# A change to a kernel

A Trainium2 kernel in Tile for eight cores. Each change is traced through the code before it is run; then its result is given, and at the end why.

## The inputs

From the reference program:

~~~python
D_MODEL = 1024
BATCH = 1
SEQ = 512
DEPTH = 2
N_MIXERS = 2
N_A = (DEPTH + 1) // 2
N_B = DEPTH // 2
D_FF = 2816
LRU_WIDTH = D_MODEL
LRU_HEADS = 16
LRU_HEAD_DIM = LRU_WIDTH // LRU_HEADS
LRU_C = 8.0
CONV_WIDTH = 4
SG_WIDTH = D_MODEL
SG_HEADS = 8
SG_HEAD_DIM = SG_WIDTH // SG_HEADS
CHUNK = 128
NORM_EPS = 1e-6
kernel_name = "hybrid_rglru_chunked_gmlp_macaron"
_drawn_inputs = setup_float32
def setup_float32(seed: int = 0) -> dict:
    key = jax.random.key(0)
    ks = jax.random.split(key, 32)
    f32 = jnp.float32
    def nrm(k, shape, fan_in):
        return jax.random.normal(k, shape, f32) * (fan_in ** -0.5)
    def gain(k, shape):
        return 1.0 + 0.05 * jax.random.normal(k, shape, f32)
    def small(k, shape):
        return 0.01 * jax.random.normal(k, shape, f32)
    x = jax.random.normal(ks[0], (BATCH, SEQ, D_MODEL), f32)
    a0 = jax.random.uniform(ks[14], (N_A, LRU_WIDTH), f32, 0.9, 0.999)
    p0 = a0 ** (1.0 / LRU_C)
    rec_lambda = jnp.log(p0) - jnp.log1p(-p0)
    return {
        "x": x,
        "ffn1_norm": gain(ks[1], (DEPTH, D_MODEL)),
        "ffn1_w_in": nrm(ks[2], (DEPTH, D_MODEL, 2 * D_FF), D_MODEL),
        "ffn1_w_out": nrm(ks[3], (DEPTH, D_FF, D_MODEL), D_FF),
        "mix_norm": gain(ks[4], (DEPTH, D_MODEL)),
        "ffn2_norm": gain(ks[5], (DEPTH, D_MODEL)),
        "ffn2_w_in": nrm(ks[6], (DEPTH, D_MODEL, 2 * D_FF), D_MODEL),
        "ffn2_w_out": nrm(ks[7], (DEPTH, D_FF, D_MODEL), D_FF),
        "rec_w_in": nrm(ks[8], (N_A, D_MODEL, 2 * LRU_WIDTH), D_MODEL),
        "rec_conv_w": nrm(ks[9], (N_A, CONV_WIDTH, LRU_WIDTH), CONV_WIDTH),
        "rec_conv_b": small(ks[10], (N_A, LRU_WIDTH)),
        "rec_gate_a_w": nrm(ks[11], (N_A, LRU_HEADS, LRU_HEAD_DIM, LRU_HEAD_DIM), LRU_HEAD_DIM),
        "rec_gate_a_b": small(ks[12], (N_A, LRU_HEADS, LRU_HEAD_DIM)),
        "rec_gate_x_w": nrm(ks[13], (N_A, LRU_HEADS, LRU_HEAD_DIM, LRU_HEAD_DIM), LRU_HEAD_DIM),
        "rec_gate_x_b": small(ks[15], (N_A, LRU_HEADS, LRU_HEAD_DIM)),
        "rec_lambda": rec_lambda,
        "rec_w_out": nrm(ks[16], (N_A, LRU_WIDTH, D_MODEL), LRU_WIDTH),
        "sg_w_in": nrm(ks[17], (N_B, D_MODEL, 2 * SG_WIDTH), D_MODEL),
        "sg_v_norm": gain(ks[18], (N_B, SG_WIDTH)),
        "sg_w_s": nrm(ks[19], (N_B, SG_HEADS, CHUNK, CHUNK), CHUNK),
        "sg_b_s": 1.0 + 0.1 * jax.random.normal(ks[20], (N_B, SG_HEADS, CHUNK), f32),
        "sg_w_out": nrm(ks[21], (N_B, SG_WIDTH, D_MODEL), SG_WIDTH),
        "final_norm": gain(ks[22], (D_MODEL,)),
    }
def setup_float32(seed=0):
    import zlib
    import numpy as np
    out = dict(_drawn_inputs(seed))
    spreads = {}
    factors = {'rec_gate_a_b': 48.25, 'rec_gate_x_b': 32.603, 'sg_v_norm': 3.62}
    for name, (base, spread) in spreads.items():
        noise = np.random.default_rng([zlib.crc32(name.encode()), seed]).standard_normal(out[name].shape)
        drawn = base * np.exp(spread * noise) if base else spread * noise
        out[name] = __import__('jax').numpy.asarray(drawn.astype(out[name].dtype))
    for name, factor in factors.items():
        out[name] = (out[name] * factor).astype(out[name].dtype)
    return out
def setup_inputs():
    return {k: jnp.asarray(v).astype(jnp.bfloat16) for k, v in setup_float32(0).items()}
~~~

## The kernel

This version passes the check below.

~~~python
from concourse import mybir
import concourse.bass as bass
from concourse.masks import make_identity
BF = mybir.dt.bfloat16
F32 = mybir.dt.float32
I32 = mybir.dt.int32
ALU = mybir.AluOpType
ACTF = mybir.ActivationFunctionType
AX = mybir.AxisListType
NCH = 4
T = 128
D = 1024
KT = 8
FF = 352
EPS = 1e-6
NS = 6
MAGIC = 1597463007.0
GROUP = [list(range(8))]
ALL = ("core_a", "core_b", "hbm")
def input_shard_spec():
    return {
        "ffn1_w_out": (None, ALL, None),
        "ffn2_w_out": (None, ALL, None),
        "rec_conv_w": (None, None, ALL),
        "rec_conv_b": (None, ALL),
        "rec_gate_a_w": (None, ALL, None, None),
        "rec_gate_a_b": (None, ALL, None),
        "rec_gate_x_w": (None, ALL, None, None),
        "rec_gate_x_b": (None, ALL, None),
        "rec_lambda": (None, ALL),
        "rec_w_out": (None, ALL, None),
        "sg_v_norm": (None, ALL),
        "sg_w_s": (None, ALL, None, None),
        "sg_b_s": (None, ALL, None),
        "sg_w_out": (None, ALL, None),
    }
class Buf:
    def __init__(self, pool, tag, shape, dt, bufs):
        self.pool, self.tag, self.shape, self.dt, self.bufs = pool, tag, shape, dt, bufs
        self.t = None
        self.users = 0
        self.taken = False
    def __getitem__(self, k):
        return self.t[k]
class Op:
    __slots__ = ("eng", "dur", "fn", "deps", "lat", "key", "bufs", "end", "n", "succ", "ready", "idx", "tail")
class Plan:
    SAME = {"PE": 0.0, "ACT": 0.13, "DVE": 0.13, "POOL": 0.06, "SP": 0.0}
    def __init__(self):
        self.ops = []
    def op(self, eng, dur, fn, deps=(), bufs=(), lat=0.0, c=0, bonus=0.0):
        o = Op()
        o.eng, o.dur, o.fn, o.lat = eng, dur, fn, lat
        o.deps = [d for d in deps if d is not None]
        o.bufs = list(bufs)
        for b in o.bufs:
            b.users += 1
        o.key = bonus - 5.0 * c
        o.end = None
        o.succ = []
        o.idx = len(self.ops)
        self.ops.append(o)
        return o
    def _delay(self, a, b):
        if a.eng == b.eng and a.lat == 0.0:
            return self.SAME[a.eng]
        return 0.2 + a.lat
    def run(self):
        for o in self.ops:
            o.n = len(o.deps)
            o.ready = 0.0
            for d in o.deps:
                d.succ.append(o)
        for o in reversed(self.ops):
            o.tail = o.dur + max([self._delay(o, s) + s.tail for s in o.succ], default=0.0)
        cand = [o for o in self.ops if o.n == 0]
        free = {e: 0.0 for e in self.SAME}
        slots = {}
        left = {}
        releases = []
        now = 0.0
        done = 0
        events = []
        while done < len(self.ops):
            for r in [r for r in releases if r[0] <= now + 1e-9]:
                slots[r[1]] -= 1
                releases.remove(r)
            progressed = True
            while progressed:
                progressed = False
                for e in free:
                    if free[e] > now + 1e-9:
                        continue
                    best = None
                    for o in cand:
                        if o.eng != e or o.ready > now + 1e-9:
                            continue
                        need = {}
                        for b in o.bufs:
                            if not b.taken:
                                need[b.tag] = need.get(b.tag, 0) + 1
                        lim = {b.tag: b.bufs for b in o.bufs}
                        if any(slots.get(t, 0) + k > lim[t] for t, k in need.items()):
                            continue
                        if best is None or o.tail + o.key > best.tail + best.key:
                            best = o
                    if best is None:
                        continue
                    o = best
                    cand.remove(o)
                    for b in o.bufs:
                        if not b.taken:
                            b.taken = True
                            slots[b.tag] = slots.get(b.tag, 0) + 1
                            b.t = b.pool.tile(b.shape, b.dt, name=b.tag, tag=b.tag, bufs=b.bufs)
                            left[id(b)] = b.users
                    o.fn()
                    o.end = now + o.dur
                    free[e] = o.end
                    for b in o.bufs:
                        left[id(b)] -= 1
                        if left[id(b)] == 0:
                            releases.append((o.end + 0.2, b.tag))
                            events.append(o.end + 0.2)
                    events.append(o.end)
                    for s in o.succ:
                        s.n -= 1
                        t = o.end + self._delay(o, s)
                        s.ready = max(s.ready, t)
                        if s.n == 0:
                            cand.append(s)
                            events.append(s.ready)
                    done += 1
                    progressed = True
            later = [t for t in events if t > now + 1e-9]
            if not later:
                assert done == len(self.ops), "schedule stuck"
                break
            now = min(later)
            events = later
        return max(o.end + o.lat for o in self.ops)
def kernel(tc, ins, outs):
    nc = tc.nc
    out = outs[0]
    pid = nc.sync.partition_id()
    pid_act = nc.scalar.partition_id()
    with (
        tc.sbuf_pool(name="wt", bufs=1) as wp,
        tc.sbuf_pool(name="wk", bufs=1) as wk,
        tc.psum_pool(name="ps", bufs=1) as pp,
        tc.manual_schedule(),
    ):
        build(tc, nc, ins, out, pid, pid_act, wp, wk, pp)
def build(tc, nc, ins, out, pid, pid_act, wp, wk, pp):
    act_, dve, pe, pool, sp = nc.scalar, nc.vector, nc.tensor, nc.gpsimd, nc.sync
    x0 = wp.tile([128, D], BF, name="x0")
    hn0 = wp.tile([128, KT, T], BF, name="hn0")
    n1 = wp.tile([16, 128], BF, name="n1")
    prA = wp.tile([24, 128], BF, name="prA")
    prB = wp.tile([24, 128], BF, name="prB")
    xown = wp.tile([64, D], BF, name="xown")
    warm = wp.tile([128, 512], BF, name="warm")
    dummy = wp.tile([128, 1], F32, name="dummy")
    dve.memset(warm[:], 0.0)
    dve.memset(dummy[:], 0.0)
    sp.dma_start(out=x0[:], in_=ins["x"][0, 0:T, :])
    act_.dma_start(out=n1[:], in_=ins["ffn1_norm"].rearrange("l (k p) -> (l k) p", p=128))
    for c in range(NCH):
        act_.dma_start(out=xown[c * 16:(c + 1) * 16, :], in_=ins["x"][0, bass.ds(pid_act * 16 + c * T, 16), :])
    act_.activation(dummy[:], dummy[:], ACTF.Silu)
    win, wout, mwin, mwout = {}, {}, {}, {}
    for key in ("f10", "f20", "f11", "f21"):
        win[key] = wp.tile([128, KT, 2, 384], BF, name=f"wi_{key}")
        wout[key] = wp.tile([128, 3, D], BF, name=f"wo_{key}")
    for key in ("rec", "sg"):
        mwin[key] = wp.tile([128, KT, 2, 128], BF, name=f"mwi_{key}")
        mwout[key] = wp.tile([128, D], BF, name=f"mwo_{key}")
    ident = wp.tile([128, 128], BF, name="ident")
    make_identity(nc, ident[:])
    for key in ("f10", "f20", "f11", "f21"):
        dve.memset(win[key][:, :, :, FF:384], 0.0)
    paced = []
    def load(out, in_, pace=True):
        d = sp.dma_start(out=out, in_=in_)
        if pace:
            if len(paced) >= 2:
                tc.add_manual_dep(d.ins, paced[-2].ins.name, mybir.DependencyInfo(
                    mybir.DependencyClass.Sync, mybir.DependencyReason.DATA), reason="pace")
            paced.append(d)
    def load_in(key, wi, l, gu, hh, pace=True):
        src = wi[l].rearrange("(k p) f -> p k f", p=128)
        load(win[key][:, hh * 4:(hh + 1) * 4, gu, 0:FF],
             src[:, hh * 4:(hh + 1) * 4, bass.ds(pid * FF + gu * 2816, FF)], pace)
    def load_out(key, wo, l, pace=True):
        load(wout[key][:, 0:2, :], wo[l, 0:256, :].rearrange("(k p) d -> p k d", p=128), pace)
        load(wout[key][0:96, 2, :], wo[l, 256:352, :], pace)
    def load_mix(key, wi, wo):
        src = wi[0].rearrange("(k p) f -> p k f", p=128)
        for gu in range(2):
            load(mwin[key][:, :, gu, :], src[:, :, bass.ds(pid * 128 + gu * 1024, 128)])
        load(mwout[key][:], wo[0])
    def load_ffn(key, wi, wo, l, pace=True):
        for gu in range(2):
            for hh in range(2):
                load_in(key, wi, l, gu, hh, pace)
        load_out(key, wo, l, pace)
    w1i, w1o, w2i, w2o = ins["ffn1_w_in"], ins["ffn1_w_out"], ins["ffn2_w_in"], ins["ffn2_w_out"]
    load_ffn("f10", w1i, w1o, 0, False)
    load_mix("rec", ins["rec_w_in"], ins["rec_w_out"])
    load(prB[0:16, :], ins["ffn2_norm"].rearrange("l (k p) -> (l k) p", p=128))
    load(prB[16:24, :], ins["final_norm"].rearrange("(k p) -> k p", p=128))
    load_ffn("f20", w2i, w2o, 0)
    load_ffn("f11", w1i, w1o, 1)
    load_mix("sg", ins["sg_w_in"], ins["sg_w_out"])
    wsraw = wp.tile([128, 128], BF, name="wsraw")
    bs = wp.tile([1, 128], BF, name="bs")
    gv = wp.tile([128, 128], BF, name="gv")
    load(wsraw[:], ins["sg_w_s"][0, 0])
    load(bs[:], ins["sg_b_s"][0])
    load(gv[:], ins["sg_v_norm"][0:1, :].broadcast_to([128, 128]))
    load_ffn("f21", w2i, w2o, 1)
    ones = wp.tile([128, 128], BF, name="ones")
    dve.memset(ones[:], 1.0 / D)
    epst = wp.tile([128, 16], BF, name="epst")
    dve.memset(epst[:], 0.0)
    hi = 1.02519989013671875e-3
    dve.memset(epst[0:1, :], hi)
    dve.memset(epst[32:33, :], EPS * D - hi)
    gw = wp.tile([128, 256], BF, name="gw")
    dve.memset(gw[:], 0.0)
    one1 = wp.tile([1, 128], BF, name="one1")
    dve.memset(one1[:], 1.0)
    rbuf = wp.tile([128, 3 + NCH * T], BF, name="rbuf")
    dve.memset(rbuf[:, 0:3], 0.0)
    hscan = [wp.tile([128, T], F32, name=f"hs{c}") for c in range(NCH)]
    hown = [wp.tile([128, KT, 16], F32, name=f"h{c}") for c in range(NCH)]
    n1t = wp.tile([128, 16], F32, name="n1t")
    pta = wp.tile([128, 24], F32, name="pta")
    ptb = wp.tile([128, 24], F32, name="ptb")
    sp2 = wp.tile([128, 1], F32, name="sp2")
    hb = wp.tile([128, 2], F32, name="hb")
    gvh = wp.tile([128, 128], F32, name="gvh")
    wsm = wp.tile([128, 128], BF, name="wsm")
    wsT = wp.tile([128, 128], BF, name="wsT")
    cdiag = wp.tile([128, 4, 128], BF, name="cdiag")
    adst = [[wp.tile([128, 8, 128], BF, name=f"ad{s}_{c}") for c in range(NCH)] for s in range(2)]
    gdst = [[wp.tile([128, 8, 128], BF, name=f"gd{s}_{c}") for c in range(NCH)] for s in range(2)]
    odst = [gdst[(NS - 1) % 2][c][:].rearrange("p r f -> p (r f)") for c in range(NCH)]
    sdst = [wp.tile([128, 8], F32, name=f"sd_{c}") for c in range(NCH)]
    def ad(s, c):
        return adst[s % 2][c]
    def gd(s, c):
        return gdst[s % 2][c]
    shared = [t[:] for ts in adst + gdst + [sdst] for t in ts]
    with tc.collective(replica_groups=GROUP, shared_outs=shared, sems=2 * NS * NCH + 2 * NCH) as cc:
        sems = list(cc.sems)
        NROW = {"ffn1_norm": (n1t, 0), "ffn2_norm": (ptb, 0), "final_norm": (ptb, 16)}
        row = 0
        for nm, src in (
            ("mix_norm", ins["mix_norm"].rearrange("l (k p) -> (l k) p", p=128)),
            ("conv_w", ins["rec_conv_w"][0]),
            ("conv_b", ins["rec_conv_b"][:, :]),
            ("lam", ins["rec_lambda"][:, :]),
            ("ba", ins["rec_gate_a_b"].rearrange("o h d -> o (h d)")),
            ("bx", ins["rec_gate_x_b"].rearrange("o h d -> o (h d)")),
        ):
            n = src.shape[0]
            pool.dma_start(out=prA[row:row + n, :], in_=src)
            NROW[nm] = (pta, row)
            row += n
        gwr = wp.tile([128, 2, 64], BF, name="gwr")
        for i, nm in enumerate(("rec_gate_a_w", "rec_gate_x_w")):
            pool.dma_start(out=gwr[:, i, :], in_=ins[nm][0].rearrange("h i j -> (h i) j"))
        P = Plan()
        def B(tag, shape, dt=F32, bufs=2):
            return Buf(wk, tag, shape, dt, bufs)
        def PB(tag, shape, dt=F32, bufs=2):
            return Buf(pp, tag, shape, dt, bufs)
        def col(nm, i=0):
            t, r = NROW[nm]
            return t[:, r + i:r + i + 1]
        def cols8(nm, l=0):
            t, r = NROW[nm]
            return t[:, r + 8 * l:r + 8 * l + 8]
        def send(src_ap, dst_ap, **kw):
            sem = sems.pop()
            inc = cc.remote_dma_broadcast_einops(dst_ap, src_ap, remote_sem=sem, **kw)
            cc.wait_inc(sem, inc, acquire=[dst_ap])
        def rsqrt(v, dep, p, n, c, bonus, vbufs):
            cost = 0.065 + n / 960.0
            y = B("rsy0" + str(n), [p, n], I32, 3)
            o = P.op("DVE", cost, lambda: dve.tensor_scalar(y[:], v().bitcast(I32), -0.5, MAGIC, ALU.mult, ALU.add),
                     [dep], [y] + vbufs, c=c, bonus=bonus)
            yap = lambda y=y: y[:].bitcast(F32)
            yb = y
            for it in range(2):
                t, t2, yn = (B(f"rs{q}{it}_{n}", [p, n], F32, 3) for q in "abc")
                o = P.op("DVE", cost, lambda t=t, yap=yap: dve.tensor_tensor(t[:], yap(), yap(), ALU.mult),
                         [o], [t, yb], c=c, bonus=bonus)
                o = P.op("DVE", cost, lambda t=t, t2=t2: dve.scalar_tensor_tensor(t2[:], t[:], -0.5, v(), ALU.mult, ALU.mult),
                         [o], [t, t2] + vbufs, c=c, bonus=bonus)
                o = P.op("DVE", cost, lambda t2=t2, yn=yn, yap=yap: dve.scalar_tensor_tensor(
                    yn[:], t2[:], 1.5, yap(), ALU.add, ALU.mult), [o], [t2, yn, yb], c=c, bonus=bonus)
                yb = yn
                yap = lambda yn=yn: yn[:]
            return yb, o
        wm = PB("y", [128, 512])
        P.op("PE", 3.5, lambda: [pe.matmul(wm[:], warm[:, 0:128], warm[:], start=True, stop=True) for _ in range(8)], [], [wm], bonus=1000)
        np1 = PB("m", [128, 16], BF)
        o = P.op("PE", 0.1, lambda: pe.transpose(np1[:], n1[:], ident[0:16, 0:16]), [], [np1], bonus=900)
        ops_n1 = P.op("DVE", 0.1, lambda: dve.tensor_copy(n1t[:], np1[:]), [o], [np1], bonus=900)
        def load_op(t):
            return P.op("SP", 0.0, lambda: None, [], lat=t, bonus=1000)
        ld = load_op(3.2)
        junk = B("junk0", [128, D], BF, 1)
        ss, v = B("ss0", [128, 1], F32, 1), B("v0", [128, 1], F32, 1)
        dg = B("dg", [128, 128], BF, 1)
        bn = 50
        o = P.op("ACT", 0.95, lambda: act_.activation(
            junk[:], x0[:], ACTF.Square, scale=1.0 / 32.0, accum_out=ss[:]), [ld], [junk, ss], bonus=bn)
        o = P.op("DVE", 0.07, lambda: dve.tensor_scalar(v[:], ss[:], EPS, None, ALU.add), [o], [ss, v], bonus=bn)
        rs, o = rsqrt(lambda: v[:], o, 128, 1, 0, bn, [v])
        o = P.op("DVE", 0.2, lambda: dve.tensor_scalar(dg[:], ident[:], rs[:], None, ALU.mult), [o], [dg, rs], bonus=bn)
        hn_ready = []
        for half in range(2):
            xp = PB("y", [128, 4, 128])
            def mm(xp=xp, half=half):
                for k in range(4):
                    kk = half * 4 + k
                    pe.matmul(xp[:, k, :], x0[:, kk * 128:(kk + 1) * 128], dg[:], start=True, stop=True)
            om = P.op("PE", 0.3, mm, [o], [xp, dg], bonus=bn)
            if half == 0:
                oe = P.op("DVE", 0.6, lambda xp=xp: dve.tensor_tensor(
                    hn0[:, 0:4, :], xp[:], n1t[:, 0:4].unsqueeze(2).broadcast_to([128, 4, 128]), ALU.mult),
                    [om, ops_n1], [xp], bonus=bn)
            else:
                def ev(xp=xp):
                    for k in range(4):
                        act_.activation(hn0[:, 4 + k, :], xp[:, k, :], ACTF.Copy, scale=n1t[:, 4 + k:5 + k])
                oe = P.op("ACT", 0.65, ev, [om, ops_n1], [xp], bonus=bn)
            hn_ready.append(oe)
        ld = load_op(4.2)
        xo = PB("m", [128, KT, 64], BF)
        def xot():
            for k in range(KT):
                pe.transpose(xo[:, k, :], xown[:, k * 128:(k + 1) * 128], ident[0:64, 0:64])
        o = P.op("PE", 0.5, xot, [ld], [xo], bonus=30)
        res_ready = [
            P.op("DVE", 0.2, lambda c=c: dve.tensor_copy(hown[c][:], xo[:, :, c * 16:(c + 1) * 16]), [o], [xo], bonus=30, c=(c - 1) % 4)
            for c in range(NCH)
        ]
        def params(raw, dst, n, t):
            prp = PB("m", [128, 24], BF)
            o = P.op("PE", 0.1, lambda: pe.transpose(prp[:, 0:n], raw[0:n, :], ident[0:n, 0:n]), [load_op(t)], [prp], bonus=10)
            return P.op("DVE", 0.12, lambda: dve.tensor_copy(dst[:, 0:n], prp[:, 0:n]), [o], [prp], bonus=10)
        p_ready = params(prA, pta, row, 9.0)
        pB_ready = params(prB, ptb, 24, 18.0)
        def rec_params():
            act_.activation(sp2[:], col("lam"), ACTF.Softplus, scale=-1.0)
            act_.activation(dummy[:], dummy[:], ACTF.Silu)
        osp = P.op("ACT", 2.8, rec_params, [p_ready])
        def rec_params2():
            dve.tensor_scalar(sp2[:], sp2[:], 2.0, None, ALU.mult)
            dve.tensor_scalar(hb[:, 0:1], col("ba"), 0.5, None, ALU.mult)
            dve.tensor_scalar(hb[:, 1:2], col("bx"), 0.5, None, ALU.mult)
            for i in range(2):
                for h in range(2):
                    dve.tensor_copy(gw[h * 64:(h + 1) * 64, i * 128 + h * 64:i * 128 + (h + 1) * 64],
                                    gwr[h * 64:(h + 1) * 64, i, :])
            for j in range(4):
                dve.tensor_scalar(cdiag[:, j, :], ident[:], col("conv_w", j), None, ALU.mult)
        rec_ready = P.op("DVE", 1.5, rec_params2, [osp])
        ld = load_op(43.0)
        o = P.op("POOL", 0.4, lambda: pool.affine_select(
            out=wsm[:], in_=wsraw[:], pattern=[[-1, 128]], compare_op=ALU.is_ge, fill=0.0, base=0, channel_multiplier=1), [ld])
        wsp = PB("m", [128, 128], BF)
        o = P.op("PE", 0.1, lambda: pe.transpose(wsp[:], wsm[:], ident[:]), [o], [wsp])
        def sgp():
            dve.tensor_copy(wsT[:], wsp[:])
            dve.tensor_scalar(gvh[:], gv[:], 0.5, None, ALU.mult)
        sg_ready = P.op("DVE", 0.4, sgp, [o], [wsp])
        def rhs(s, c, k):
            if s == 0 and c == 0:
                return hn0[:, k, :]
            return gd(s - 1, c)[:].rearrange("p r (k t) -> p k r t", k=KT)[:, k]
        def out_proj(s, c, dep, a, acts, w, nk, scale):
            ysend = B("ysend", [128, 8, 128], BF, 3)
            evs = []
            for half in range(2):
                y = PB("y", [128, 4, 128])
                def mm(half=half, y=y):
                    for m in range(4):
                        mo = (half * 4 + m) * 128
                        for k in range(nk):
                            r = 96 if k == 2 else 128
                            lhsT = w[0:r, k, mo:mo + 128] if nk > 1 else w[:, mo:mo + 128]
                            pe.matmul(y[:, m, :], lhsT, acts(k)[0:r], start=(k == 0), stop=(k == nk - 1))
                o = P.op("PE", 4 * nk * 0.067, mm, [dep], [y, a], c=c)
                def ev(half=half, y=y):
                    yv = ysend[:].rearrange("p s (m t) -> p m s t", m=KT)
                    act_.activation(yv[:, half * 4:(half + 1) * 4], y[:].rearrange("p m (s t) -> p m s t", s=8),
                                    ACTF.Copy, scale=scale)
                evs.append(P.op("ACT", 0.48, ev, [o], [y, ysend], c=c, bonus=2))
            return P.op("POOL", 0.1, lambda: send(ysend[:], ad(s, c)[:], rearrange="R p S f -> S p R f"),
                        evs, [ysend], lat=1.5, c=c, bonus=20)
        def in_proj(s, c, deps, w, gu, m, ps, sl):
            def mm():
                for k in range(KT):
                    pe.matmul(sl(ps), w[:, k, gu, m * 128:(m + 1) * 128], rhs(s, c, k), start=(k == 0), stop=(k == KT - 1))
            return P.op("PE", KT * 0.067, mm, deps, [ps], c=c)
        def ffn(s, c, key, scale, deps):
            w = win[key]
            g = PB("g", [128, 3, 128])
            u = PB("u", [128, 3, 128])
            og = [in_proj(s, c, deps, w, 0, m, g, lambda ps, m=m: ps[:, m, :]) for m in range(3)]
            ou = [in_proj(s, c, deps + og, w, 1, m, u, lambda ps, m=m: ps[:, m, :]) for m in range(3)]
            sg = B("sgt", [128, 3, 128], F32, 2)
            a = B("act", [128, 3, 128], BF, 2)
            o = P.op("ACT", 0.4, lambda: act_.activation(sg[:], g[:], ACTF.Silu), og, [g, sg], c=c)
            o = P.op("DVE", 0.47, lambda: dve.tensor_tensor(a[:], sg[:], u[:], ALU.mult), [o] + ou, [sg, u, a], c=c, bonus=2)
            return out_proj(s, c, o, a, lambda k: a[:, k, :], wout[key], 3, scale)
        def gelu2(ps, sl, dep, nm, odt, c):
            x2, z, z2, th = (B(nm + q, [128, T]) for q in ("x2", "z", "z2", "th"))
            g2 = B(nm + "g2", [128, T], odt)
            o = P.op("ACT", 0.16, lambda: act_.activation(x2[:], sl(ps), ACTF.Square), [dep], [ps, x2], c=c)
            o = P.op("ACT", 0.2, lambda: act_.activation(z[:], x2[:], ACTF.Copy, scale=0.044715, bias=1.0), [o], [x2, z], c=c)
            o = P.op("DVE", 0.2, lambda: dve.tensor_tensor(z2[:], z[:], sl(ps), ALU.mult), [o], [z, z2, ps], c=c)
            o = P.op("ACT", 0.2, lambda: act_.activation(th[:], z2[:], ACTF.Tanh, scale=0.7978845608028654), [o], [z2, th], c=c)
            o = P.op("DVE", 0.2, lambda: dve.scalar_tensor_tensor(g2[:], th[:], 1.0, sl(ps), ALU.add, ALU.mult), [o], [th, ps, g2], c=c)
            return g2, o
        scan_dep = [None]
        def rec(s, c, deps):
            w = mwin["rec"]
            ps = PB("g", [128, 2, 128])
            opr = in_proj(s, c, deps, w, 1, 0, ps, lambda p: p[:, 1, :])
            opy = in_proj(s, c, deps + [opr], w, 0, 0, ps, lambda p: p[:, 0, :])
            off = 3 + c * T
            o = P.op("ACT", 0.16, lambda: act_.activation(rbuf[:, off:off + T], ps[:, 1, :], ACTF.Copy), [opr], [ps], c=c)
            gp = PB("u", [128, 3, 128])
            def conv():
                for j in range(4):
                    b = off - 3 + j
                    pe.matmul(gp[:, 2, :], cdiag[:, j, :], rbuf[:, b:b + T], start=(j == 0), stop=(j == 3))
            o = P.op("PE", 0.27, conv, [o, rec_ready], [gp], c=c, bonus=5)
            rcb = B("rcb", [128, T], BF)
            orc = P.op("ACT", 0.16, lambda: act_.activation(rcb[:], gp[:, 2, :], ACTF.Identity, bias=col("conv_b")), [o], [gp, rcb], c=c)
            def gates():
                for i in range(2):
                    pe.matmul(gp[:, i, :], gw[:, i * 128:(i + 1) * 128], rcb[:], start=True, stop=True)
            ogt = P.op("PE", 0.14, gates, [orc], [gp, rcb], c=c, bonus=5)
            ta, tx, tp, tpc, r1a, r1, av, y0, tx1, m1 = (B(q, [128, T]) for q in ("ta", "tx", "tp", "tpc", "r1a", "r1", "av", "qy0", "tx1", "m1"))
            o = P.op("ACT", 0.16, lambda: act_.activation(ta[:], gp[:, 0, :], ACTF.Tanh, bias=hb[:, 0:1], scale=0.5), [ogt], [gp, ta], c=c, bonus=2)
            otp = P.op("ACT", 0.2, lambda: act_.activation(tp[:], ta[:], ACTF.Tanh, bias=sp2[:], scale=sp2[:]), [o], [ta, tp], c=c, bonus=2)
            otx = P.op("ACT", 0.16, lambda: act_.activation(tx[:], gp[:, 1, :], ACTF.Tanh, bias=hb[:, 1:2], scale=0.5), [ogt], [gp, tx], c=c)
            o = P.op("POOL", 0.27, lambda: pool.tensor_scalar(tx1[:], tx[:], 1.0, None, ALU.add), [otx], [tx, tx1], c=c)
            om1 = P.op("POOL", 0.4, lambda: pool.tensor_tensor(m1[:], tx1[:], rcb[:], ALU.mult), [o], [tx1, m1, rcb], c=c)
            otc = P.op("DVE", 0.14, lambda: dve.tensor_scalar(tpc[:], tp[:], 0.0, None, ALU.max), [otp], [tp, tpc], c=c)
            o = P.op("DVE", 0.14, lambda: dve.tensor_scalar(r1a[:], tpc[:], 1.0, None, ALU.add), [otc], [tpc, r1a], c=c)
            or1 = P.op("DVE", 0.2, lambda: dve.reciprocal(r1[:], r1a[:]), [o], [r1a, r1], c=c)
            oav = P.op("POOL", 0.27, lambda: pool.tensor_scalar(av[:], r1[:], 2.0, -1.0, ALU.mult, ALU.add), [or1], [r1, av], c=c)
            om2 = P.op("DVE", 0.2, lambda: dve.tensor_tensor(m1[:], m1[:], r1[:], ALU.mult), [or1, om1], [r1, m1], c=c)
            y, oy = rsqrt(lambda: tpc[:], otc, 128, T, c, 0, [tpc])
            w1 = B("w1", [128, T])
            bx = B("bx", [128, T])
            o = P.op("DVE", 0.2, lambda: dve.tensor_tensor(w1[:], tpc[:], y[:], ALU.mult), [oy], [tpc, y, w1], c=c)
            o = P.op("DVE", 0.2, lambda: dve.tensor_tensor(bx[:], m1[:], w1[:], ALU.mult), [o, om2], [m1, w1, bx], c=c)
            osc = P.op("DVE", 0.3, lambda: dve.tensor_tensor_scan(
                hscan[c][:], av[:], bx[:], 0.0 if c == 0 else hscan[c - 1][:, T - 1:T], ALU.mult, ALU.add),
                [o, oav, scan_dep[0]], [av, bx], c=c)
            scan_dep[0] = osc
            g2, og = gelu2(ps, lambda p: p[:, 0, :], opy, "ry", F32, c)
            a = B("ract", [128, T], BF)
            o = P.op("DVE", 0.2, lambda: dve.scalar_tensor_tensor(a[:], g2[:], 0.5, hscan[c][:], ALU.mult, ALU.mult), [osc, og], [g2, a], c=c)
            return out_proj(s, c, o, a, lambda k: a[:], mwout["rec"], 1, 1.0)
        def sgm(s, c, deps):
            w = mwin["sg"]
            ps = PB("g", [128, 2, 128])
            opv = in_proj(s, c, deps, w, 1, 0, ps, lambda p: p[:, 1, :])
            opu = in_proj(s, c, deps + [opv], w, 0, 0, ps, lambda p: p[:, 0, :])
            vt, ov = gelu2(ps, lambda p: p[:, 1, :], opv, "sv", BF, c)
            v2 = PB("u", [128, 128], BF)
            ot = P.op("PE", 0.1, lambda: pe.transpose(v2[:], vt[:], ident[:]), [ov], [vt, v2], c=c, bonus=5)
            junk, st, ms = B("sjunk", [128, T]), B("st", [128, 1]), B("sms", [128, 1])
            o = P.op("ACT", 0.2, lambda: act_.activation(junk[:], v2[:], ACTF.Square, scale=0.5 / 32.0, accum_out=st[:]), [ot], [v2, junk, st], c=c)
            o = P.op("POOL", 0.1, lambda: send(st[:], sdst[c][:], repeat="R p f -> S p (R f)"), [o], [st], lat=1.3, c=c, bonus=20)
            u2, ou = gelu2(ps, lambda p: p[:, 0, :], opu, "ry", F32, c)
            o = P.op("DVE", 0.1, lambda: dve.tensor_reduce(ms[:], sdst[c][:], AX.X, ALU.add), [o], [ms], c=c)
            ms2 = B("sms2", [128, 1])
            o = P.op("DVE", 0.07, lambda: dve.tensor_scalar(ms2[:], ms[:], EPS, None, ALU.add), [o], [ms, ms2], c=c)
            rstd, o = rsqrt(lambda: ms2[:], o, 128, 1, c, 0, [ms2])
            vn = B("svn", [128, T], BF)
            o = P.op("DVE", 0.2, lambda: dve.scalar_tensor_tensor(vn[:], v2[:], rstd[:], gvh[:], ALU.mult, ALU.mult), [o, sg_ready], [v2, rstd, vn], c=c)
            sps = PB("m", [128, 128])
            def spat():
                pe.matmul(sps[:], one1[:], bs[:], start=True, stop=False)
                pe.matmul(sps[:], vn[:], wsT[:], start=False, stop=True)
            o = P.op("PE", 0.15, spat, [o], [sps, vn], c=c, bonus=5)
            a = B("ract", [128, T], BF)
            o = P.op("DVE", 0.2, lambda: dve.scalar_tensor_tensor(a[:], u2[:], 0.5, sps[:], ALU.mult, ALU.mult), [o, ou], [u2, sps, a], c=c)
            return out_proj(s, c, o, a, lambda k: a[:], mwout["sg"], 1, 1.0)
        def owner(s, c, gname, gl, dep):
            bn = 8
            d = ad(s, c)
            t1, t2, t3 = B("t1", [128, 4, 128], BF), B("t2", [128, 2, 128]), B("t3", [128, 128])
            h = hown[c]
            o = P.op("DVE", 0.335, lambda: dve.tensor_tensor(t1[:], d[:, 0:4], d[:, 4:8], ALU.add), [dep], [t1], c=c, bonus=bn)
            o = P.op("DVE", 0.335, lambda: dve.tensor_tensor(t2[:], t1[:, 0:2], t1[:, 2:4], ALU.add), [o], [t1, t2], c=c, bonus=bn)
            o = P.op("DVE", 0.2, lambda: dve.tensor_tensor(t3[:], t2[:, 0], t2[:, 1], ALU.add), [o], [t2, t3], c=c, bonus=bn)
            hf = h[:].rearrange("p k t -> p (k t)")
            oh = P.op("DVE", 0.2, lambda: dve.tensor_tensor(hf, hf, t3[:], ALU.add), [o, res_ready[c]], [t3], c=c, bonus=bn)
            return norm(s, c, gname, gl, oh)
        def norm(s, c, gname, gl, oh):
            bn = 8
            h = hown[c]
            sq = B("hsq", [128, KT, 16], BF)
            osq = P.op("ACT", 0.2, lambda: act_.activation(sq[:], h[:], ACTF.Square), [oh], [sq], c=c, bonus=bn)
            last = s == NS - 1
            hg = B("hgl" if last else "hg", [128, KT, 16], BF if last else F32)
            gready = {"ffn1_norm": ops_n1, "mix_norm": p_ready}.get(gname, pB_ready)
            ohg = P.op("POOL", 0.41, lambda: pool.tensor_tensor(
                hg[:], h[:], cols8(gname, gl).unsqueeze(2).broadcast_to([128, KT, 16]), ALU.mult), [oh, gready], [hg], c=c, bonus=bn)
            if last:
                return final(c, sq, osq, hg, ohg)
            nps = PB("m", [128, 16])
            def nmm():
                pe.matmul(nps[:], ones[:], epst[:], start=True, stop=False)
                for k in range(KT):
                    pe.matmul(nps[:], ones[:], sq[:, k, :], start=False, stop=(k == KT - 1))
            o = P.op("PE", 0.3, nmm, [osq], [nps, sq], c=c, bonus=bn + 10)
            rstd, o = rsqrt(lambda: nps[:], o, 128, 16, c, bn, [nps])
            hn = B("hnsend", [128, KT, 16], BF, 3)
            o = P.op("DVE", 0.2, lambda: dve.tensor_tensor(
                hn[:], hg[:], rstd[:].unsqueeze(1).broadcast_to([128, KT, 16]), ALU.mult), [o, ohg], [hn, hg, rstd], c=c, bonus=bn)
            return P.op("POOL", 0.1, lambda: send(hn[:].rearrange("p k t -> p (k t)"), gd(s, c)[:], repeat="R p f -> S p R f"),
                        [o], [hn], lat=1.5, c=c, bonus=20)
        def final(c, sq, osq, hg, ohg):
            bn = 8
            nps = PB("m", [16, 1])
            def nmm():
                pe.matmul(nps[:], epst[:], ones[:, 0:1], start=True, stop=False)
                for k in range(KT):
                    pe.matmul(nps[:], sq[:, k, :], ones[:, 0:1], start=False, stop=(k == KT - 1))
            o = P.op("PE", 0.3, nmm, [osq], [nps, sq], c=c, bonus=bn + 10)
            rstd, o = rsqrt(lambda: nps[:], o, 16, 1, c, bn, [nps])
            op = PB("m", [16, D], BF)
            def tr():
                for k in range(KT):
                    pe.transpose(op[:, k * 128:(k + 1) * 128], hg[:, k, :], ident[:])
            ot = P.op("PE", 0.55, tr, [ohg], [op, hg], c=c, bonus=bn + 10)
            ob = B("ob", [16, D], BF)
            oa = P.op("DVE", 0.55, lambda: dve.tensor_scalar(ob[:, 0:512], op[:, 0:512], rstd[:], None, ALU.mult), [o, ot], [op, ob, rstd], c=c, bonus=bn)
            oc = P.op("ACT", 0.5, lambda: act_.activation(ob[:, 512:D], op[:, 512:D], ACTF.Copy, scale=rstd[:]), [o, ot], [op, ob, rstd], c=c, bonus=bn)
            o = P.op("POOL", 0.1, lambda: send(ob[:], odst[c], repeat="R t d -> S (R t) d"), [oa, oc], [ob], lat=1.5, c=c, bonus=20)
            return P.op("SP", 0.5, lambda: sp.dma_start(out=out[0, c * T:(c + 1) * T, :], in_=odst[c]), [o], lat=2.0, c=c)
        wload = {"f10": 7.0, "rec": 16.0, "f20": 26.0, "f11": 36.0, "sg": 42.0, "f21": 55.0}
        wl = {k: load_op(v) for k, v in wload.items()}
        for c in range(NCH):
            o = hn_ready if c == 0 else [norm(-1, c, "ffn1_norm", 0, res_ready[c])]
            o = ffn(0, c, "f10", 0.5, o + [wl["f10"]])
            o = owner(0, c, "mix_norm", 0, o)
            o = rec(1, c, [o, wl["rec"]])
            o = owner(1, c, "ffn2_norm", 0, o)
            o = ffn(2, c, "f20", 0.5, [o, wl["f20"]])
            o = owner(2, c, "ffn1_norm", 1, o)
            o = ffn(3, c, "f11", 0.5, [o, wl["f11"]])
            o = owner(3, c, "mix_norm", 1, o)
            o = sgm(4, c, [o, wl["sg"]])
            o = owner(4, c, "ffn2_norm", 1, o)
            o = ffn(5, c, "f21", 0.5, [o, wl["f21"]])
            owner(5, c, "final_norm", 0, o)
        P.run()
~~~

## The check

Each version is built for the chip and then run in the instruction-level simulator with its race detector on. The run must end, and the outputs must be finite and agree with the reference within bounds. A version can fail by a data race, a semaphore race, a deadlock, NaN or inf, wrong values, a read of memory that it has not written, or a refusal by the build. The simulator fills memory that was never written with NaN and refuses most reads of bytes that still belong to an earlier tile. Tile gives a tile its slot at its first write; tiles of one tag take their slots in the order in which the code first writes them, while other ready work may be reordered; a deadlock over slots is found when the kernel is built. The race detector takes semaphore waits and drains, with what follows from them, as order. Queue order serves between TensorE's matmuls and transposes, except in the row-tile case below; on another engine it does not order a compute instruction's write after an earlier compute instruction's read, whatever the distance. It also counts as data races, when nothing orders them, two engines on one PSUM bank and 32-partition quadrant, reads included; two matmuls from different row tiles of one tiling mode into one bank and quadrant; and two Pool instructions in which different Q7 cores both read or both write the same 16 partitions, the cores being counted from each operand's start partition. A wait on an engine's compute instruction covers its earlier compute instructions. Most reads of SBUF or PSUM bytes last written under another tensor's name are refused, padding included.

## Change 1, to the kernel above

~~~diff
--- before.py
+++ after.py
@@ -14,7 +14,8 @@
 FF = 352
 EPS = 1e-6
 NS = 6
-MAGIC = 1597463007.0
+MAGIC = 1597063007.0
+RA, RB, RC = -3.1477206393832047, 4.454175598622117, 0.4335691566076589
 GROUP = [list(range(8))]
 ALL = ("core_a", "core_b", "hbm")
 def input_shard_spec():
@@ -291,24 +292,19 @@
             y = B("rsy0" + str(n), [p, n], I32, 3)
             o = P.op("DVE", cost, lambda: dve.tensor_scalar(y[:], v().bitcast(I32), -0.5, MAGIC, ALU.mult, ALU.add),
                      [dep], [y] + vbufs, c=c, bonus=bonus)
-            yap = lambda y=y: y[:].bitcast(F32)
-            yb = y
-            for it in range(2):
-                t, t2, yn = (B(f"rs{q}{it}_{n}", [p, n], F32, 3) for q in "abc")
-                o = P.op("DVE", cost, lambda t=t, yap=yap: dve.tensor_tensor(t[:], yap(), yap(), ALU.mult),
-                         [o], [t, yb], c=c, bonus=bonus)
-                o = P.op("DVE", cost, lambda t=t, t2=t2: dve.scalar_tensor_tensor(t2[:], t[:], -0.5, v(), ALU.mult, ALU.mult),
-                         [o], [t, t2] + vbufs, c=c, bonus=bonus)
-                o = P.op("DVE", cost, lambda t2=t2, yn=yn, yap=yap: dve.scalar_tensor_tensor(
-                    yn[:], t2[:], 1.5, yap(), ALU.add, ALU.mult), [o], [t2, yn, yb], c=c, bonus=bonus)
-                yb = yn
-                yap = lambda yn=yn: yn[:]
-            return yb, o
+            yap = lambda: y[:].bitcast(F32)
+            t, z, w, r = (B(f"rs{q}_{n}", [p, n], F32, 3) for q in "tzwr")
+            kw = dict(c=c, bonus=bonus)
+            o = P.op("DVE", cost, lambda: dve.tensor_tensor(t[:], yap(), yap(), ALU.mult), [o], [t, y], **kw)
+            o = P.op("DVE", cost, lambda: dve.tensor_tensor(z[:], t[:], v(), ALU.mult), [o], [t, z] + vbufs, **kw)
+            o = P.op("DVE", cost, lambda: dve.scalar_tensor_tensor(w[:], z[:], RA, z[:], ALU.add, ALU.mult), [o], [z, w], **kw)
+            o = P.op("DVE", cost, lambda: dve.scalar_tensor_tensor(r[:], w[:], RB, yap(), ALU.add, ALU.mult), [o], [w, r, y], **kw)
+            return r, o
         wm = PB("y", [128, 512])
         P.op("PE", 3.5, lambda: [pe.matmul(wm[:], warm[:, 0:128], warm[:], start=True, stop=True) for _ in range(8)], [], [wm], bonus=1000)
         np1 = PB("m", [128, 16], BF)
         o = P.op("PE", 0.1, lambda: pe.transpose(np1[:], n1[:], ident[0:16, 0:16]), [], [np1], bonus=900)
-        ops_n1 = P.op("DVE", 0.1, lambda: dve.tensor_copy(n1t[:], np1[:]), [o], [np1], bonus=900)
+        ops_n1 = P.op("DVE", 0.1, lambda: dve.tensor_scalar(n1t[:], np1[:], RC, None, ALU.mult), [o], [np1], bonus=900)
         def load_op(t):
             return P.op("SP", 0.0, lambda: None, [], lat=t, bonus=1000)
         ld = load_op(3.2)
@@ -349,12 +345,16 @@
             P.op("DVE", 0.2, lambda c=c: dve.tensor_copy(hown[c][:], xo[:, :, c * 16:(c + 1) * 16]), [o], [xo], bonus=30, c=(c - 1) % 4)
             for c in range(NCH)
         ]
-        def params(raw, dst, n, t):
+        def params(raw, dst, n, t, ng):
+            def cp():
+                dve.tensor_scalar(dst[:, 0:ng], prp[:, 0:ng], RC, None, ALU.mult)
+                if n > ng:
+                    dve.tensor_copy(dst[:, ng:n], prp[:, ng:n])
             prp = PB("m", [128, 24], BF)
             o = P.op("PE", 0.1, lambda: pe.transpose(prp[:, 0:n], raw[0:n, :], ident[0:n, 0:n]), [load_op(t)], [prp], bonus=10)
-            return P.op("DVE", 0.12, lambda: dve.tensor_copy(dst[:, 0:n], prp[:, 0:n]), [o], [prp], bonus=10)
-        p_ready = params(prA, pta, row, 9.0)
-        pB_ready = params(prB, ptb, 24, 18.0)
+            return P.op("DVE", 0.2, cp, [o], [prp], bonus=10)
+        p_ready = params(prA, pta, row, 9.0, 16)
+        pB_ready = params(prB, ptb, 24, 18.0, 24)
         def rec_params():
             act_.activation(sp2[:], col("lam"), ACTF.Softplus, scale=-1.0)
             act_.activation(dummy[:], dummy[:], ACTF.Silu)
@@ -377,7 +377,7 @@
         o = P.op("PE", 0.1, lambda: pe.transpose(wsp[:], wsm[:], ident[:]), [o], [wsp])
         def sgp():
             dve.tensor_copy(wsT[:], wsp[:])
-            dve.tensor_scalar(gvh[:], gv[:], 0.5, None, ALU.mult)
+            dve.tensor_scalar(gvh[:], gv[:], 0.5 * RC, None, ALU.mult)
         sg_ready = P.op("DVE", 0.4, sgp, [o], [wsp])
         def rhs(s, c, k):
             if s == 0 and c == 0:
@@ -428,6 +428,16 @@
             o = P.op("ACT", 0.2, lambda: act_.activation(th[:], z2[:], ACTF.Tanh, scale=0.7978845608028654), [o], [z2, th], c=c)
             o = P.op("DVE", 0.2, lambda: dve.scalar_tensor_tensor(g2[:], th[:], 1.0, sl(ps), ALU.add, ALU.mult), [o], [th, ps, g2], c=c)
             return g2, o
+        def gelu2_pool(ps, sl, dep, nm, c):
+            xs, x2, z, z2, th, th1, g2 = (B(nm + q, [128, T]) for q in ("xs", "x2", "z", "z2", "th", "th1", "g2"))
+            o0 = P.op("ACT", 0.16, lambda: act_.activation(xs[:], sl(ps), ACTF.Copy), [dep], [ps, xs], c=c)
+            o = P.op("ACT", 0.2, lambda: act_.activation(x2[:], xs[:], ACTF.Square), [o0], [xs, x2], c=c)
+            o = P.op("ACT", 0.2, lambda: act_.activation(z[:], x2[:], ACTF.Copy, scale=0.044715, bias=1.0), [o], [x2, z], c=c)
+            o = P.op("POOL", 0.38, lambda: pool.tensor_tensor(z2[:], z[:], xs[:], ALU.mult), [o], [z, z2, xs], c=c)
+            o = P.op("ACT", 0.2, lambda: act_.activation(th[:], z2[:], ACTF.Tanh, scale=0.7978845608028654), [o], [z2, th], c=c)
+            o = P.op("POOL", 0.27, lambda: pool.tensor_scalar(th1[:], th[:], 1.0, None, ALU.add), [o], [th, th1], c=c)
+            o = P.op("POOL", 0.38, lambda: pool.tensor_tensor(g2[:], th1[:], xs[:], ALU.mult), [o], [th1, xs, g2], c=c)
+            return g2, o
         scan_dep = [None]
         def rec(s, c, deps):
             w = mwin["rec"]
@@ -455,20 +465,31 @@
             o = P.op("POOL", 0.27, lambda: pool.tensor_scalar(tx1[:], tx[:], 1.0, None, ALU.add), [otx], [tx, tx1], c=c)
             om1 = P.op("POOL", 0.4, lambda: pool.tensor_tensor(m1[:], tx1[:], rcb[:], ALU.mult), [o], [tx1, m1, rcb], c=c)
             otc = P.op("DVE", 0.14, lambda: dve.tensor_scalar(tpc[:], tp[:], 0.0, None, ALU.max), [otp], [tp, tpc], c=c)
-            o = P.op("DVE", 0.14, lambda: dve.tensor_scalar(r1a[:], tpc[:], 1.0, None, ALU.add), [otc], [tpc, r1a], c=c)
-            or1 = P.op("DVE", 0.2, lambda: dve.reciprocal(r1[:], r1a[:]), [o], [r1a, r1], c=c)
+            kw = dict(c=c, bonus=1)
+            o1 = P.op("POOL", 0.27, lambda: pool.tensor_scalar(r1a[:], tpc[:], 1.0, None, ALU.add), [otc], [tpc, r1a], **kw)
+            rv = B("rv0", [128, T])
+            o = P.op("POOL", 0.27, lambda rv=rv: pool.tensor_scalar(rv[:], tpc[:], -0.470588, 0.941176, ALU.mult, ALU.add), [otc], [tpc, rv], **kw)
+            for it in range(2):
+                e, f = B(f"re{it}", [128, T]), B(f"rf{it}", [128, T])
+                nx = r1 if it else B("rv1", [128, T])
+                o = P.op("POOL", 0.38, lambda e=e, rv=rv: pool.tensor_tensor(e[:], r1a[:], rv[:], ALU.mult), [o, o1], [r1a, rv, e], **kw)
+                o = P.op("POOL", 0.27, lambda e=e, f=f, q=(1.0, 1.00173)[1 - it]: pool.tensor_scalar(f[:], e[:], -q, 2.0 * q, ALU.mult, ALU.add), [o], [e, f], **kw)
+                o = P.op("POOL", 0.38, lambda f=f, rv=rv, nx=nx: pool.tensor_tensor(nx[:], rv[:], f[:], ALU.mult), [o], [f, rv, nx], **kw)
+                rv = nx
+            or1 = o
             oav = P.op("POOL", 0.27, lambda: pool.tensor_scalar(av[:], r1[:], 2.0, -1.0, ALU.mult, ALU.add), [or1], [r1, av], c=c)
-            om2 = P.op("DVE", 0.2, lambda: dve.tensor_tensor(m1[:], m1[:], r1[:], ALU.mult), [or1, om1], [r1, m1], c=c)
+            m2 = B("m2", [128, T])
+            om2 = P.op("POOL", 0.38, lambda: pool.tensor_tensor(m2[:], m1[:], r1[:], ALU.mult), [or1, om1], [r1, m1, m2], c=c, bonus=1)
             y, oy = rsqrt(lambda: tpc[:], otc, 128, T, c, 0, [tpc])
             w1 = B("w1", [128, T])
             bx = B("bx", [128, T])
-            o = P.op("DVE", 0.2, lambda: dve.tensor_tensor(w1[:], tpc[:], y[:], ALU.mult), [oy], [tpc, y, w1], c=c)
-            o = P.op("DVE", 0.2, lambda: dve.tensor_tensor(bx[:], m1[:], w1[:], ALU.mult), [o, om2], [m1, w1, bx], c=c)
+            o = P.op("DVE", 0.2, lambda: dve.scalar_tensor_tensor(w1[:], tpc[:], RC, y[:], ALU.mult, ALU.mult), [oy], [tpc, y, w1], c=c)
+            o = P.op("DVE", 0.2, lambda: dve.tensor_tensor(bx[:], m2[:], w1[:], ALU.mult), [o, om2], [m2, w1, bx], c=c)
             osc = P.op("DVE", 0.3, lambda: dve.tensor_tensor_scan(
                 hscan[c][:], av[:], bx[:], 0.0 if c == 0 else hscan[c - 1][:, T - 1:T], ALU.mult, ALU.add),
                 [o, oav, scan_dep[0]], [av, bx], c=c)
             scan_dep[0] = osc
-            g2, og = gelu2(ps, lambda p: p[:, 0, :], opy, "ry", F32, c)
+            g2, og = gelu2_pool(ps, lambda p: p[:, 0, :], opy, "ry", c)
             a = B("ract", [128, T], BF)
             o = P.op("DVE", 0.2, lambda: dve.scalar_tensor_tensor(a[:], g2[:], 0.5, hscan[c][:], ALU.mult, ALU.mult), [osc, og], [g2, a], c=c)
             return out_proj(s, c, o, a, lambda k: a[:], mwout["rec"], 1, 1.0)
@@ -483,7 +504,7 @@
             junk, st, ms = B("sjunk", [128, T]), B("st", [128, 1]), B("sms", [128, 1])
             o = P.op("ACT", 0.2, lambda: act_.activation(junk[:], v2[:], ACTF.Square, scale=0.5 / 32.0, accum_out=st[:]), [ot], [v2, junk, st], c=c)
             o = P.op("POOL", 0.1, lambda: send(st[:], sdst[c][:], repeat="R p f -> S p (R f)"), [o], [st], lat=1.3, c=c, bonus=20)
-            u2, ou = gelu2(ps, lambda p: p[:, 0, :], opu, "ry", F32, c)
+            u2, ou = gelu2_pool(ps, lambda p: p[:, 0, :], opu, "ry", c)
             o = P.op("DVE", 0.1, lambda: dve.tensor_reduce(ms[:], sdst[c][:], AX.X, ALU.add), [o], [ms], c=c)
             ms2 = B("sms2", [128, 1])
             o = P.op("DVE", 0.07, lambda: dve.tensor_scalar(ms2[:], ms[:], EPS, None, ALU.add), [o], [ms, ms2], c=c)
~~~

### Trace

1. The hunks in order.
   - Constants: `MAGIC` lowered by 400000; `RA, RB, RC` added.
   - `rsqrt`: two Newton rounds become one quadratic. Tags `rst_n`, `rsz_n`, `rsw_n`, `rsr_n` (3 bufs) replace six tags per `n`.
   - `n1t` copy becomes a multiply by `RC`.
   - `params` gains `ng`; columns `0:ng` of `pta`/`ptb` are scaled by `RC`.
   - `gvh` scale becomes `0.5 * RC`.
   - `gelu2_pool` is new, with tags `ryxs` and `ryth1`.
   - `rec`: reciprocal on Pool (`rv0`, `rv1`, `re0/1`, `rf0/1`); `m2` replaces the in-place `m1`; `w1` takes `RC`; gelu moves to Pool.
   - `sgm`: the u half uses `gelu2_pool`.

2. Is the new root accurate? With z = y²v, the code forms r = y·((z+RA)·z+RB), and `RC` follows elsewhere, so q(z) = 0.43357z² − 1.36475z + 1.93119 must equal 1/√z.
   - v=1: bits 1597063007 − 532676608 = 1064386399, which is 126.8847·2²³, so y=0.9424 and z=0.888. q=1.0612 against 1.0612.
   - v=1.5: y=0.8174, z=1.002, q≈0.999, matching.
   - v=2: y=0.6924, z=0.959.
   - v=3.54: y≈0.5, z≈0.885.
   - At the wider edges z=0.85 and z=1.03 the errors are 2.4e-4 and 1.3e-4.
   These lie well below bf16 resolution. The Trainium skill's VectorE page states that integer operands are computed in fp32. Here the rounding step is at most 128 units of bits, negligible in a seed.

3. Does v = 0 give inf or NaN? `tpc` is clamped with `max` at 0, so exact zeros occur. The seed bits divided by 2²³ give 190.38, so y = 1.38·2⁶³ ≈ 1.27e19. Then t ≈ 1.6e38, below the fp32 maximum of 3.4e38; z = 0; w = 0; r ≈ 5.7e19. `w1` computes (0·RC)·r = 0. Everything stays finite.

4. Is `RC` applied exactly once at every consumer?
   - First norm: `rs` goes through `dg` into `xp`, and `hn0` multiplies by `n1t`, scaled, in both the DVE and ACT halves.
   - `norm`: `hg = h * cols8(...)`. `ffn1_norm` is in `n1t`; `mix_norm` is the first entry of the load loop, rows 0..15, so `ng=16` covers both layers; `ffn2_norm` (0..15) and `final_norm` (16..23) are in `ptb` with `ng=24`.
   - `final` multiplies `hg` by `rstd`, so once.
   - `rec`: `w1` carries `RC`. `sgm`: `gvh` carries it.
   The remaining `pta` columns (4 conv_w, conv_b, lam, ba, bx; rows 16..23, total 24) are copied unscaled by `tensor_copy(dst[:, ng:n], ...)`. For `prB`, n equals ng and that copy is skipped. No consumer is doubled or missed.

5. Do closures bind the wrong tile? In `rsqrt`, `y`, `t`, `z`, `w`, `r` are assigned once per call, so late binding is harmless. In `params`, `prp` is assigned before `cp` runs. In the reciprocal loop, `e`, `f`, `rv`, `nx` and `q` are default arguments. `r1a` and `r1` never change. Closed.

6. Does the reciprocal converge? The start is 0.941176 − 0.470588t for t in [0,1]. The product with 1+t is 0.941 at t=0, 1.059 at t=0.5 and 0.941 at t=1. Trip `it=0` uses index 1−0, q=1.00173: the product becomes 1.00173·(1−0.00346) to 1.00173, an error of ±0.00173. Trip `it=1` uses q=1.0 and leaves about 3e-6, with `nx = r1`. Its tail feeds `av = 2·r1 − 1`, accurate enough for a scan across 512 steps.

7. Do the dependency and buffer lists cover the reads? First trip: `e` depends on `o` (rv0) and `o1` (r1a), listing `[r1a, rv, e]`. `f` lists `[e, f]`; `nx` lists `[f, rv, nx]`. `om2` lists `r1, m1, m2` and depends on `or1, om1`; `bx` reads `m2` under `om2`. In `rsqrt`, `y` is listed in all its readers (the `t` and `r` ops), and `v` in the seed and `z` through `vbufs`. For `norm`, `nps` is therefore held until its last read. Each of these reads follows, through `deps`, the op that writes its tile, so no unwritten bytes are read there.

8. Are operands legal? `gelu2_pool` copies PSUM into `xs` on ACT; every Pool operand after that is in SBUF, as the Trainium skill's PSUM page requires of GpSimd. The DVE `z` op has one PSUM input (`v()` in `norm`). `scalar_tensor_tensor(w, z, RA, z)` has both inputs at partition 0, in SBUF. Gelu arithmetic: `z2 = (1+0.044715x²)x`, `g2=(tanh+1)x`, as before, with the 0.5 applied at `a`.

9. Could the added Pool work race between its cores? All the new Pool tiles are [128, T] from partition 0, so core k touches 16k..16k+15 in each operand. Cross-engine edges and reuse of slots come from Tile's tracking. In the PSUM bank of `ps`, DVE accesses are removed and an ACT read added; same-bank pairs are serialised there.

10. Can more Pool work ahead of sends hang the cores? Every core issues the same plan, and each `send` pops a semaphore in emission order, so send/wait pairs line up. The chain that guards reuse of `gd` still holds: `a` needs `g2`, which needs `xs`, which needs `opy`, and the scan needs `opr`; so both readers of `gd` precede the next `ad` send.

11. Can the planner stick on two-buffer tags? The danger is later chunks taking both `av` or `bx` slots before an earlier chunk scans, or conv of chunk c being issued before chunk c−1's `rbuf` copy. The key subtracts 5 per chunk, and chunks enter `rec` through staggered `owner` calls, so for the `av` or `bx` slots c+2 would have to overtake c, and for `rbuf` c would have to overtake c−1. The new loads lengthen Pool chains uniformly. `ryg2` may be held while waiting for a scan, but no scan needs it. This is a remaining doubt that rests on the planned order, not a shown cycle.

12. Does SBUF overflow? The wp pool sums to about 136736 bytes per partition. The wk pool, with the new tags (rsqrt 9120, reciprocal 6144, `ry` 7168, `m2` 1024), is about 67232. The total is 203968 against roughly 212992, leaving about 9 KB.

13. Weighing: the arithmetic holds, scaling is applied once everywhere, and operands are legal. The riskiest new access is Pool's gelu on a PSUM result, closed by `act_.activation(xs[:], sl(ps), ACTF.Copy)`. What is left is the re-planned schedule of step 11. The forecast is a pass.

Verdict before the run: it passes the check (chance of passing: 86 in 100).

### Result

The version passed the check.

## Why change 1 passed

A near version read memory that it had not written, or went out of bounds:

~~~text
concourse.bass_interp.WorkerFailure: Worker process crashed during simulation: 1 (exit code 1), 2 (exit code 1), 3 (exit code 1), 4 (exit code 1), 5 (exit code 1), 6 (exit code 1), 7 (exit code 1)
Worker 1 raised RuntimeError: Attempt to read data for sbuf tensor r1a_939 (id: 172) accessed memory that's uninitialized
(The other workers' errors are in this exception's `raised`, and on stderr.)
~~~

From that version to this one:

~~~diff
--- before.py
+++ after.py
@@ -467,5 +467,5 @@
             otc = P.op("DVE", 0.14, lambda: dve.tensor_scalar(tpc[:], tp[:], 0.0, None, ALU.max), [otp], [tp, tpc], c=c)
             kw = dict(c=c, bonus=1)
-            o = P.op("POOL", 0.27, lambda: pool.tensor_scalar(r1a[:], tpc[:], 1.0, None, ALU.add), [otc], [tpc, r1a], **kw)
+            o1 = P.op("POOL", 0.27, lambda: pool.tensor_scalar(r1a[:], tpc[:], 1.0, None, ALU.add), [otc], [tpc, r1a], **kw)
             rv = B("rv0", [128, T])
             o = P.op("POOL", 0.27, lambda rv=rv: pool.tensor_scalar(rv[:], tpc[:], -0.470588, 0.941176, ALU.mult, ALU.add), [otc], [tpc, rv], **kw)
@@ -473,5 +473,5 @@
                 e, f = B(f"re{it}", [128, T]), B(f"rf{it}", [128, T])
                 nx = r1 if it else B("rv1", [128, T])
-                o = P.op("POOL", 0.38, lambda e=e, rv=rv: pool.tensor_tensor(e[:], r1a[:], rv[:], ALU.mult), [o], [r1a, rv, e], **kw)
+                o = P.op("POOL", 0.38, lambda e=e, rv=rv: pool.tensor_tensor(e[:], r1a[:], rv[:], ALU.mult), [o, o1], [r1a, rv, e], **kw)
                 o = P.op("POOL", 0.27, lambda e=e, f=f, q=(1.0, 1.00173)[1 - it]: pool.tensor_scalar(f[:], e[:], -q, 2.0 * q, ALU.mult, ALU.add), [o], [e, f], **kw)
                 o = P.op("POOL", 0.38, lambda f=f, rv=rv, nx=nx: pool.tensor_tensor(nx[:], rv[:], f[:], ALU.mult), [o], [f, rv, nx], **kw)
~~~

`r1a` carried the risk. The planner calls `o.fn()` when it picks an op, and orders picks by `deps` with their planned times and by `o.tail + o.key`; `bufs` only takes slots or waits for them, and puts no writer before a reader. Emission order therefore becomes program order.

The line that keeps this version right is `e`'s list `[o, o1]`, with the add that writes `r1a` named `o1`. `e` enters `cand` only after that write has been emitted.

In the near version the add was stored in `o` and overwritten by the `rv0` op, so no op depended on it. Its tail was its own 0.27, while `rv0` headed the whole reciprocal and scan chain. Both became candidates after `otc`; `rv0` went first, and `e` needed only `rv0`. `e` becomes ready 0.06 after `rv0` ends, so the add likely lost that gap to other Pool work in at least one chunk (the pick order is not printed). `e` then took the `r1a` slot and read it unwritten: "sbuf tensor r1a_939 ... accessed memory that's uninitialized". The message names the tensor but not the reading instruction; only the two `e` ops read `r1a`.

The rule comes from the planner's code and the message. The fit, the reciprocal and the placement of `RC` also hold.

On a chip. No chip run of this version is shown, and a pass in the simulator leaves that open.

The trace in hindsight. The forecast was right. Step 7 decided it: `e` "depends on `o` (rv0) and `o1` (r1a)". Step 13 instead ranks the PSUM copy `xs` as riskiest; the near run shows the `r1a` order was.
Step 2: "the errors are 2.4e-4 and 1.3e-4" is false; recounted they are 2.5e-4 and 1.4e-4. The seed keeps z within about 0.885 to 1.005, where checked errors are near 2e-5.
Step 9: "an ACT read added" is false: `Copy` replaces `Square` as the one ACT read of that half.
Step 12's totals recount exactly, each tile padded to 32 bytes.
Step 11 was left as a doubt about planned order; the pass settles that the planner did not stick and `rbuf` was written in time.

To carry over. When a self-made planner emits ops by priority, check that every reader of a new intermediate has its writer in `deps`, directly or through a chain of them. A result variable reassigned before use silently drops that edge, and listing the buffer does not restore it.
